# A change to a kernel

A Trainium2 kernel in raw Bass. Each change is traced through the code before it is run; then its result is given, and at the end why.

## The inputs

From the reference program:

~~~python
D_MODEL = 1024
BATCH = 1
SEQ = 128
DEPTH = 1
DEC_BATCH = 1
DEC_SEQ = 512
PAST_LEN = 128
GRID_W = 64
POOL_WIDTH = 512
POOL_GROUPS = 4
POOL_GROUP_DIM = POOL_WIDTH // POOL_GROUPS
POOL_WINDOWS = (2, 4, 8, 16)
N_RET_HEADS = 4
RET_DK = 128
RET_DV = 256
RET_QK_WIDTH = N_RET_HEADS * RET_DK
RET_V_WIDTH = N_RET_HEADS * RET_DV
IN_WIDTH = POOL_WIDTH + 2 * RET_QK_WIDTH + 2 * RET_V_WIDTH
RET_CHUNK = 128
N_BRANCHES = 2
N_EXPERTS = 16
EXPERT_FF = 2816
EC_CAPACITY_FACTOR = 2
ROPE_BASE = 10000.0
EPS = 1e-6
kernel_name = "hybrid_pool_retention_ec_moe_diffusion_step"
_drawn_inputs = setup_inputs
def setup_inputs(seed: int = 0) -> dict:
    key = jax.random.key(seed)
    ks = jax.random.split(key, 26)
    f32 = jnp.float32
    nrm = lambda k, shape, s: jax.random.normal(k, shape, f32) * s
    gamma0 = 1.0 - 2.0 ** (-5.0 - np.arange(N_RET_HEADS, dtype=np.float32))
    decay_init = jnp.asarray(np.log(-np.log(gamma0)).astype(np.float32))
    return {
        "x_prompt": nrm(ks[0], (BATCH, SEQ, D_MODEL), 1.0),
        "x_sample": nrm(ks[1], (DEC_BATCH, DEC_SEQ, D_MODEL), 1.0),
        "c": nrm(ks[2], (DEC_BATCH, D_MODEL), 1.0),
        "state_ret": nrm(ks[3], (DEC_BATCH, DEPTH, 2, N_RET_HEADS, RET_DK, RET_DV), 1.0),
        "c_ctx": nrm(ks[4], (D_MODEL,), 1.0),
        "w_ada": nrm(ks[5], (DEPTH, D_MODEL, 6 * D_MODEL), 0.5 * D_MODEL ** -0.5),
        "b_ada": nrm(ks[6], (DEPTH, 6 * D_MODEL), 0.02),
        "norm1_g": 1.0 + nrm(ks[7], (DEPTH, D_MODEL), 0.02),
        "w_in": nrm(ks[8], (DEPTH, D_MODEL, IN_WIDTH), D_MODEL ** -0.5),
        "w_pool": nrm(ks[9], (DEPTH, POOL_GROUPS, POOL_GROUP_DIM, POOL_GROUP_DIM), POOL_GROUP_DIM ** -0.5),
        "pool_scale": 1.0 + nrm(ks[10], (DEPTH, POOL_WIDTH), 0.02),
        "w_pool_out": nrm(ks[11], (DEPTH, POOL_WIDTH, D_MODEL), POOL_WIDTH ** -0.5),
        "ret_decay": decay_init[None, None, :] + nrm(ks[12], (DEPTH, 2, N_RET_HEADS), 0.05),
        "ret_gn_g": 1.0 + nrm(ks[13], (DEPTH, RET_V_WIDTH), 0.02),
        "w_ret_out": nrm(ks[14], (DEPTH, RET_V_WIDTH, D_MODEL), RET_V_WIDTH ** -0.5),
        "w_branch_gate": nrm(ks[15], (DEPTH, D_MODEL, N_BRANCHES * D_MODEL), D_MODEL ** -0.5),
        "b_branch_gate": nrm(ks[16], (DEPTH, N_BRANCHES * D_MODEL), 0.02),
        "w_out": nrm(ks[17], (DEPTH, D_MODEL, D_MODEL), D_MODEL ** -0.5),
        "norm2_g": 1.0 + nrm(ks[18], (DEPTH, D_MODEL), 0.02),
        "w_router": nrm(ks[19], (DEPTH, D_MODEL, N_EXPERTS), D_MODEL ** -0.5),
        "w_exp_gate": nrm(ks[20], (DEPTH, N_EXPERTS, D_MODEL, EXPERT_FF), D_MODEL ** -0.5),
        "w_exp_up": nrm(ks[21], (DEPTH, N_EXPERTS, D_MODEL, EXPERT_FF), D_MODEL ** -0.5),
        "w_exp_down": nrm(ks[22], (DEPTH, N_EXPERTS, EXPERT_FF, D_MODEL), EXPERT_FF ** -0.5),
        "final_norm_g": 1.0 + nrm(ks[23], (D_MODEL,), 0.02),
    }
def setup_inputs(seed=0):
    import zlib
    import numpy as np
    out = dict(_drawn_inputs(seed))
    spreads = {}
    factors = {'pool_scale': 8.0,
     'ret_gn_g': 8.0,
     'b_branch_gate': 8.0,
     'norm2_g': 8.0,
     'final_norm_g': 2.907}
    for name, (base, spread) in spreads.items():
        noise = np.random.default_rng([zlib.crc32(name.encode()), seed]).standard_normal(out[name].shape)
        drawn = base * np.exp(spread * noise) if base else spread * noise
        out[name] = __import__('jax').numpy.asarray(drawn.astype(out[name].dtype))
    for name, factor in factors.items():
        out[name] = (out[name] * factor).astype(out[name].dtype)
    return out
~~~

## The kernel

This version passes the check below. Parts that the changes do not touch are left out, as marked.

~~~python
import numpy as np
import concourse.bass as bass
from concourse import mybir
from contextlib import ExitStack
F32 = mybir.dt.float32
F32R = mybir.dt.float32r
I32 = mybir.dt.int32
U32 = mybir.dt.uint32
ALU = mybir.AluOpType
ACT = mybir.ActivationFunctionType
AX = mybir.AxisListType
P = 128
D = 1024
KT = D // P
L_S, L_P = 512, 128
NS = L_S // P
NT = NS + 1
T = L_S + L_P
# ... lines 19 to 24 left out
NE = 16
FF = 2816
C_S, C_P = 2 * L_S // NE, 2 * L_P // NE
# ... lines 28 to 41 left out
FH = FF // 2
Q = P // 4
NX = 3
FC = FH // 4
# ... lines 46 to 52 stand in the diff
UP_BANK = (5, 6, 7)
FN = FC // 2
STEP = (("g", 0), ("d", 0), ("g", 1), ("d", 1), ("g", 2), ("d", 2), ("d", 3), ("g", 3), ("u", 0), ("u", 1), ("u", 2), ("u", 3))
POS = {piece: t for t, piece in enumerate(STEP)}
# ... lines 57 to 61 left out
AHEAD = 6
SPARE_END = L_P + Q - C_P
# ... lines 64 to 124 left out
    on = [[("on", h - 1, u)] if h else [] for u in range(3)]
# ... lines 126 to 132 left out
    for kind in ("q", "k"):
# ... lines 134 to 157 left out
    for kind in ("q", "k"):
# ... lines 159 to 164 left out
    for lt in ORDER:
# ... lines 166 to 173 left out
class Plan:
    def __init__(self, units, banks):
        self.at = {u: i for i, (u, _) in enumerate(units)}
        self.engine = [e for _, e in units]
        self.banks = banks
        self.n = len(units)
    def bank(self, u):
# ... lines 181 to 199 left out
def build(nc, x_prompt, x_sample, c, state_ret, c_ctx, w_ada, b_ada, norm1_g, w_in, w_pool, pool_scale,
# ... lines 201 to 203 left out
    with ctx:
        base = 16512
        def at(name, offset, shape, dt=F32):
            return nc.alloc_sbuf_tensor_at(name, shape, dt, offset=base + offset)
        A, X, CC, RT, HT, M0 = 0, 45056, 65536, 116736, 141312, 174080
# ... lines 209 to 258 left out
        small = misc("small", [P, 64])
        wr_sb = misc("wr_sb", [P, KT, NE])
        wp_sb = misc("wp_sb", [P, 4, P])
        dead = place[0]
# ... lines 263 to 284 left out
        ring = [at(f"ring{i}", o, [P, PIECE]) for i, o in enumerate(
# ... lines 286 to 302 left out
        top_v = at("top_v", dead + 30816, [NE, NX * Q])
        top_i = at("top_i", dead + 31200, [NE, CAP], U32)
        top_f = at("top_f", dead + 31584, [NE, NX * Q])
        x_g, xs_t = at("x_g", dead, [P, NX, DC]), at("xs_t", dead + 3072, [P, NX, KT * Q])
# ... lines 307 to 328 stand in the diff
        gate_p = at("gate_p", dead + 30496, [P, FTH, Q // 2])
        low, high, minus_high = kpow[:, 4:5], kpow[:, 5:6], kpow[:, 6:7]
        def unit(u):
            both = xu_a[:, :, 2 * u:2 * u + 2, :] if u < 8 else xu_b[:, :, 2 * u - 16:2 * u - 14, :]
# ... lines 333 to 335 left out
        bank = [ctx.enter_context(nc.psum_tensor(f"bank{i}", [P, 512], F32)) for i in range(8)]
        ada_ps = bank[7]
        h2_dram = nc.dram_tensor("h2_scratch", (T + Q - C_P, D), F32, kind="Internal").ap()
        acc_dram = nc.dram_tensor("acc_scratch", (T + Q - C_P, D), F32, kind="Internal").ap()
        h2_rows, acc_rows, ys_rows, yp_rows = (
            d.rearrange("t (c w) -> (t c) w", c=4) for d in (h2_dram, acc_dram, y_sample[0], y_prompt[0]))
        ada_dram = nc.dram_tensor("ada_scratch", (96, P), F32, kind="Internal").ap()
        def sem(name):
            return ctx.enter_context(nc.semaphore(name))
# ... lines 345 to 354 left out
        s_x2, s_fg = sem("s_x2done"), sem("s_fg")
        s_ms, s_sqrt, s_rstd, s_xn = sem("s_ms"), sem("s_sqrt"), sem("s_rstd"), sem("s_xn")
# ... lines 357 to 364 left out
        s_state, s_outst, s_stdma = sem("s_state"), sem("s_outst"), sem("s_stdma")
        s_mv, s_osq, s_on = sem("s_mv"), sem("s_osq"), sem("s_on")
# ... lines 367 to 373 stand in the diff
        s_mixfree = sem("s_mixfree")
        dve_step, act_step = sem("dve_step"), sem("act_step")
        s_sh2, s_lg = sem("s_sh2"), sem("s_lg")
        wo_full, wo_read = sem("wo_full"), sem("wo_read")
        s_h2, s_h2w, s_acc = sem("s_h2"), [sem(f"s_h2w{i}") for i in range(NT)], sem("s_acc")
        s_rmax, s_rexp, s_aff = sem("s_rmax"), sem("s_rexp"), sem("s_aff")
# ... lines 380 to 385 stand in the diff
        s_up2, s_upt, x_dve, x_act, s_xn2 = (sem(n) for n in ("s_up2", "s_upt", "x_dve", "x_act", "s_xn2"))
        s_hold = sem("s_hold")
        s_topp, s_xp, s_gath0 = sem("s_topp"), sem("s_xp"), sem("s_gath0")
# ... lines 389 to 394 stand in the diff
            r0 = SPARE_END + lt * P if lt < NS else 0
            return slice(r0, r0 + P)
# ... lines 397 to 414 left out
        def landed(n):
# ... lines 416 to 419 left out
        def load_vectors(eng, first, last):
            row = 0
            for i, v in enumerate((c[0], c_ctx, norm1_g[0], norm2_g[0], ret_gn_g[0], pool_scale[0],
                                   b_branch_gate[0], b_ada[0])):
                n = v.shape[0] // P
                if first <= i < last:
                    dst, landed = (cond_rows[row:row + n, :], s_cond) if i < 2 else (vec_rows[row - 16:row - 16 + n, :], s_vec)
# ... lines 427 to 430 left out
        def _(sp):
# ... lines 432 to 454 left out
            for n in range(11, len(BLOCKS)):
# ... lines 456 to 460 left out
                else:
                    sp.wait_ge(w_lo_done, NTH[left])
# ... lines 463 to 465 left out
            def gate_up(s, slot, up, i, e, half, ahead):
                sp.wait_ge(e_used, s + 1)
                src = (w_exp_gate, w_exp_up)[up][0, ahead:NE][expert_at(e)].rearrange("a (p k) f -> p (a k) f", k=KT)\
                    [:, 2 * i:2 * i + 2, (1 - half) * FH:(2 - half) * FH]
                sp.dma_start(ring[slot][:, 0:2 * FH].rearrange("p (k f) -> p k f", f=FH), src).then_inc(e_landed[slot], 16)
            def down(s, slot, i, e, half):
                sp.wait_ge(e_used, s + 1)
                src = w_exp_down[0, expert_at(e), (1 - half) * FH:(2 - half) * FH, :].rearrange("a (p f) d -> p (a f d)", f=FTH)\
                    [:, DOWN_AT[i] * D:(DOWN_AT[i] + DOWN_N[i]) * D]
                sp.dma_start(ring[slot][:, 0:DOWN_N[i] * D], src).then_inc(e_landed[slot], 16)
            def step(s, e, half, e_down):
                for t in range(RING):
                    slot = (FIRST + t) % RING
                    if half and t == EARLY - FIRST:
                        for lt in range(NT):
                            sp.wait_ge(s_h2w[lt], 16)
                    kind, i = STEP[t]
                    if kind == "d":
                        down(s + t, slot, i, e_down, 1 - half)
# ... lines 485 to 502 stand in the diff
        def _(pool):
# ... lines 504 to 517 left out
            ):
                pool.dma_start(dst, src).then_inc(s_const, 16)
# ... lines 520 to 618 left out
            for d in (h2_dram, acc_dram):
                pool.dma_start(d[L_P:SPARE_END, :], x_prompt[0, 0:Q - C_P, :]).then_inc(s_spare, 16)
# ... lines 621 to 627 left out
                pool.dma_start(x2[:, lt, :], x_dram(lt)).then_inc(s_x2in[lt], 16)
# ... lines 629 to 645 stand in the diff
            for cnd in range(2):
                for q in range(4):
                    pool.dma_start(g2_q[q * Q:(q + 1) * Q, cnd, :].rearrange("p (j q) -> p j q", j=2),
                                   ada_row(5, cnd)[:, 2 * q:2 * q + 2, :].to_broadcast([Q, 2, P])).then_inc(s_g2, 16)
# ... lines 650 to 661 stand in the diff
            hold()
            def expert(e):
# ... lines 664 to 668 left out
                pool.wait_ge(e_rows, NX * e + NX)
# ... lines 670 to 674 left out
            pool.wait_ge(e_comb, STEPS)
            pool.dma_start(fg_b[:], final_norm_g.rearrange("(a n) -> a n", a=1).to_broadcast([P, D])).then_inc(s_fg, 16)
            for q in range(4):
# ... lines 678 to 692 stand in the diff
            src = tr(("t", kind, lt))
            dst = (q_t if kind == "q" else k_t)[:, :, lt * P:(lt + 1) * P]
            nc.scalar.activation(dst, src[:, :].rearrange("p (a b) -> p a b", a=H), ACT.Copy).then_inc(tr_read["act"], 1)
        def on_t(h, u, tr):
            n = 2 if u < 2 else 1
            src = tr(("on", h, u))[:, 0:n * DV].rearrange("p (t a b) -> p a t b", t=n, a=2)
            dst = o_t[:, 2 * h:2 * h + 2, 2 * u * P:(2 * u + n) * P].rearrange("p a (t b) -> p a t b", t=n)
            nc.scalar.activation(dst, src, ACT.Copy).then_inc(tr_read["act"], 1)
        @block.scalar
        def _(act):
            steps = [0]
            def tick(ins):
                steps[0] += 1
                ins.then_inc(act_step, 1)
                act.wait_ge(act_step, steps[0])
            load_vectors(act, 0, 8)
            def split(nth):
# ... lines 710 to 712 left out
                act.wait_ge(*landed(INDEX[b]))
# ... lines 714 to 857 left out
            for b in MAIN:
# ... lines 859 to 866 left out
                for cc in range(4 if kind == "po" else 2):
                    for f in range(2):
# ... lines 869 to 890 left out
                        elif kind in ("sr", "sp"):
# ... lines 892 to 895 left out
                            dst, b0 = (mix, 8) if kind == "sr" else (sig_p, 0)
# ... lines 897 to 953 left out
            def evictions(r):
# ... lines 955 to 966 left out
                for c in range(4):
                    rows = slice(c * Q, c * Q + Q // 2)
                    nc.scalar.activation(silu_g[rows, 2, :], bank[1][rows, 0:FC], ACT.Copy).then_inc(e_evict, 1)
# ... lines 970 to 974 left out
            def up_copy(r):
                act.wait_ge(e_used, RING * r + RING + FIRST + RING)
                nc.scalar.activation(silu_g[:, 2, :], bank[UP_BANK[2]][:, 0:FC], ACT.Copy).then_inc(s_up2, 1)
            def even_step(e):
# ... lines 979 to 985 left out
                for j in range(2):
                    ins = nc.scalar.activation(xs_t[:, 2, :].rearrange("p (k t) -> p k t", t=Q)[:, :, j * Q // 2:(j + 1) * Q // 2],
                                               half, ACT.Copy)
                ins.then_inc(e_xt, 2)
            def odd_step(e):
# ... lines 991 to 1000 stand in the diff
                even_step(e)
                odd_step(e)
            evictions(STEPS - 2)
            silu(STEPS - 2)
# ... lines 1005 to 1024 stand in the diff
            def tick(ins):
                steps[0] += 1
                ins.then_inc(dve_step, 1)
                dve.wait_ge(dve_step, steps[0])
# ... lines 1029 to 1131 left out
            def rotate(s):
                kind, lt = "qk"[s // NT], s % NT
                dve.wait_ge(acc_read["act"], ACT_READ[kind, lt])
                if kind == "q":
                    if lt >= 2:
                        dve.wait_ge(tr_full, TR.full(("t", "q", lt - 2)))
                    dst = q_rope[:, lt % 2, :]
                else:
                    dst = k_n[:, lt, :]
# ... lines 1141 to 1198 left out
            def moments(h, u):
                tiles = range(2 * u, min(2 * u + 2, NT))
# ... lines 1201 to 1205 left out
                for lt in tiles:
                    done = s_mv
                    if u < 2:
                        steps[0] += 1
                        done = dve_step
# ... lines 1211 to 1325 left out
            def softmax(group, lo, n):
# ... lines 1327 to 1332 left out
                dve.wait_ge(s_rexp, group + 1)
                tick(nc.vector.reduce_sum(a, rows, AX.X))
                tick(nc.vector.reciprocal(b, a))
                nc.vector.tensor_tensor(rows, rows, b.unsqueeze(2).to_broadcast([P, n, NE]), ALU.mult).then_inc(s_aff, 1)
            def top_k(group, cap, c0):
                dve.wait_ge(tr_read["act"], TR_ACT["af", group, 0])
# ... lines 1339 to 1352 left out
            residual(2)
            second_norm(2)
# ... lines 1355 to 1360 stand in the diff
            own = ident[0:NE, NE - 1:NE]
            nc.vector.tensor_scalar(top_v[:, CAP:], top_v[:, C_S:CAP], own, None, ALU.mult)
            nc.vector.scalar_tensor_tensor(out=top_f[:, CAP:], in0=top_f[:, C_S:CAP], scalar=own,
                                           in1=edge[0:NE, 4, :], op0=ALU.mult, op1=ALU.add).then_inc(s_topp, 1)
# ... lines 1365 to 1370 stand in the diff
                nc.vector.tensor_copy(gate_all[:, :, x0:x1].rearrange("p e x -> p x e"), src).then_inc(gate_out, 1)
            def transpose_rows(x, dst=xs_t):
                return nc.vector.transpose(dst[:, x, :].rearrange("p (k t) -> p k t", k=KT),
                                           x_g[:, x, :].rearrange("p (r k) -> p k r", k=KT))
# ... lines 1375 to 1381 stand in the diff
            softmax(1, 0, NS)
            top_k(0, C_S, 0)
            dve.wait_ge(s_top, CAP // 8)
            nc.vector.tensor_copy(top_f[:, 0:C_S], top_i[:, 0:C_S]).then_inc(s_top, 1)
            lists(0, 0, 2, e_idx, s_idx)
# ... lines 1387 to 1393 stand in the diff
                ins.then_inc(s_xn2, 1)
# ... lines 1395 to 1404 left out
            def piece_sums(r, i, first, last):
                slot = (FIRST + POS["g", i]) % RING
                dve.wait_ge(e_landed[slot], 16 * r + (16 if slot >= FIRST else 32))
                w = ring[slot][:, 0:2 * FH].rearrange("p (k c n f) -> p k c n f", k=2, c=4, n=2)
                for j in range(first, last):
                    k, n, kk, nn, sign = SUMS[j]
                    nc.vector.tensor_tensor(sums[:, (N_SUM * i + j) % SUM_SLOTS], w[:, k, :, n, :], w[:, kk, :, nn, :],
                                            ALU.add if sign > 0 else ALU.subtract).then_inc(sums_done, 1)
            def gate_done(r, i):
                dve.wait_ge(e_used, RING * r + RING + FIRST + POS["g", i] + 1)
# ... lines 1415 to 1425 left out
            def combine(r):
# ... lines 1427 to 1453 left out
                nc.vector.tensor_tensor(gate_p[:], turned[:, :, 0:Q // 2], turned[:, :, Q // 2:], ALU.add).then_inc(e_comb, 1)
            def hidden(r, out):
                for x in range(2):
# ... lines 1457 to 1459 left out
                    nc.vector.tensor_tensor(hid[:, x, :], silu_g[:, x, :], bank[UP_BANK[x]][:, 0:FC], ALU.mult).then_inc(e_mul, 1)
                for x in range(2):
                    dve.wait_ge(e_mul, 2 * r + x + 4)
                    nc.vector.transpose(out[:, :, x * Q:(x + 1) * Q],
                                        hid[:, x, :].rearrange("p (r f) -> p f r", f=FTH)).then_inc(e_hid, 1)
# ... lines 1465 to 1469 left out
                nc.vector.tensor_tensor(out[:, :, 2 * Q:].rearrange("p f (j t) -> p f j t", j=2),
                                        turned.rearrange("p f (j t) -> p f j t", j=2),
# ... lines 1472 to 1478 stand in the diff
            tick(nc.vector.tensor_tensor(first, part[0], part[1], ALU.add))
            tick(nc.vector.tensor_tensor(first, first, part[2], ALU.add))
            tick(nc.vector.tensor_tensor(first, first, part[3], ALU.add))
# ... lines 1482 to 1486 left out
            dve.wait_ge(s_acc, 16 * NT)
# ... lines 1488 to 1490 left out
            def products(i):
                for x in range(NX):
                    dve.wait_ge(e_silu if x < 2 else e_comb, x % 2 + 1)
                    nc.vector.tensor_tensor(hid[:, x, :], silu_g[:, x, :], bank[UP_BANK[x]][:, 0:FC], ALU.mult).then_inc(e_mul, 1)
            def hidden_transpose(i, out):
                for x in range(NX):
                    dve.wait_ge(e_mul, NX * i + x + 1)
                    nc.vector.transpose(out[:, :, x * Q:(x + 1) * Q],
                                        hid[:, x, :].rearrange("p (r f) -> p f r", f=FTH)).then_inc(e_hid, 1)
            def scaled(dst, x):
                return nc.vector.scalar_tensor_tensor(
# ... lines 1502 to 1508 stand in the diff
                    scaled(out_rows[:, x, :], x).then_inc(e_out, 1)
            def rows_second(e):
                nc.vector.tensor_copy(idx_scatter[:].unsqueeze(1), idx_all[:, expert_at(e), :]).then_inc(e_idx, 1)
                for x in range(NX):
                    scaled(hid[:, x, 0:DC], x).then_inc(e_out, 1)
                for x in range(NX):
                    dve.wait_ge(e_out, 2 * NX * e + NX + x + 1)
                    nc.vector.tensor_tensor(out_rows[:, x, :], out_rows[:, x, :], hid[:, x, 0:DC], ALU.add).then_inc(e_rows, 1)
            def down_done(r):
                dve.wait_ge(e_used, RING * r + RING + FIRST + POS["d", 3] + 1)
            def even_step(e):
                nc.vector.tensor_copy(idx_gather[:].unsqueeze(1), idx_all[:, expert_at(e + 1), :]).then_inc(e_idx, 1)
# ... lines 1521 to 1529 left out
            def odd_step(e):
# ... lines 1531 to 1533 left out
                dve.wait_ge(e_rows, NX * e + NX)
                combine(2 * e + 1)
# ... lines 1536 to 1545 stand in the diff
            products(0)
            hidden_transpose(0, hid_t)
            with dve.Fori(0, NE - 1) as e:
                even_step(e)
                odd_step(e)
            done = 2 * NX * (NE - 1)
            step_sums(STEPS - 2)
            down_done(STEPS - 2)
# ... lines 1554 to 1581 stand in the diff
            def acc(u):
# ... lines 1583 to 1594 left out
            def ada(b):
                n = INDEX["ada", b]
                pe.wait_ge(*landed(n))
# ... lines 1598 to 1867 left out
            def router(i):
                lt = ORDER[i]
                pe.wait_ge(tr_read["act"], TR_READ_H2[lt])
                for k in range(KT):
                    ins = mm(bank[LG_BANK[lt]][:, lt * NE:(lt + 1) * NE], h2_t[:, i % 2, k * P:(k + 1) * P], wr_sb[:, k, :],
                             start=k == 0, stop=k == KT - 1)
                    if i == 3 and k == 0:
                        ins.then_inc(e_used, EARLY - 3)
                ins.then_inc(s_lg, 1)
            def aff_transpose(group, tiles):
                pe.wait_ge(s_aff, 2 - group)
                o = tr(("af", group, 0))
                for lt in tiles:
                    ins = transpose(o[0:NE, (lt % NS) * P:(lt % NS + 1) * P], aff[:, lt, :])
                    if lt == 0:
                        ins.then_inc(e_used, RING - EARLY)
                ins.then_inc(tr_full, 1)
            def spread(unit, top, tiles):
                o = tr(unit)
                for x in tiles:
                    for c in range(4):
# ... lines 1889 to 1901 stand in the diff
                pe.wait_ge(w_lo_done, NTH["wo", j])
                for i in range(2):
                    if j == 0:
                        wo_banks(i)
                    for kk in range(2):
                        if i == 0:
                            pe.wait_ge(s_glo, 24 + 2 * (2 * j + kk + 1))
                        for z in range(3):
                            for c in range(2):
# ... lines 1911 to 1913 left out
                                elif j == 3 and kk == 1 and z + i + c == 0:
                                    ins.then_inc(e_used, 1)
# ... lines 1916 to 1938 left out
            h2_transpose(4)
# ... lines 1940 to 1947 stand in the diff
                prompt_rows(t)
            def keep_warm(n):
                for i in range(n):
                    mm(bank[3][0:Q, 0:P], ident[:, 0:Q], ident[:, 0:P], start=True, stop=True)
# ... lines 1952 to 1958 stand in the diff
                w = ring[slot][:, 0:DOWN_N[i] * D].rearrange("p (f d) -> p f d", d=D)
                for j in range(DOWN_N[i]):
                    f = DOWN_AT[i] + j
                    for x in range(NX):
                        for c in range(4):
                            ins = mm(bank[5 + x // 2][c * Q:(c + 1) * Q, x % 2 * DC:(x % 2 + 1) * DC],
                                     hid_t[:, f, x * Q:(x + 1) * Q], w[:, j, c * DC:(c + 1) * DC],
                                     start=f == 0 and x != 1, stop=f == FTH - 1, skip_group_check=True)
                ins.then_inc(e_used, 1)
            def gate(r, i, slot):
# ... lines 1969 to 1980 left out
                ins.then_inc(e_used, 1)
            def up(i, slot):
                w = ring[slot][:, 0:2 * FH].rearrange("p (k f) -> p k f", f=FH)
                for x in range(NX) if i else reversed(range(NX)):
                    for kk in range(2):
                        k = 2 * i + kk
                        for c in range(4):
                            ins = mm(bank[UP_BANK[x]][c * Q:(c + 1) * Q, 0:FC], xs_t[:, x, k * Q:(k + 1) * Q],
                                     w[:, kk, c * FC:(c + 1) * FC], start=k == 0, stop=k == KT - 1)
                    if i == 3 and x < 2:
# ... lines 1991 to 1998 stand in the diff
                    kind, i = STEP[t]
# ... lines 2000 to 2006 left out
                    if (kind, i) == ("u", 0):
                        pe.wait_ge(e_xt, r + 2)
                        pe.wait_ge(e_out, NX * r + NX)
                    pe.wait_ge(e_landed[slot], 16 * r + (16 if slot >= FIRST else 32))
                    if kind == "g":
                        gate(r, i, slot)
                    elif kind == "d":
# ... lines 2014 to 2021 stand in the diff
                w = ring[slot][:, 0:DOWN_N[i] * D].rearrange("p (f d) -> p f d", d=D)
                for j in range(DOWN_N[i]):
                    f = DOWN_AT[i] + j
                    for c in range(4):
# ... lines 2026 to 2046 stand in the diff
           + [(k, 0, T, 2 * k + 2) for k in range(2, KT)])
# ... lines 2048 to 2088 left out
~~~

## The check

Each version is built for the chip and then run in the instruction-level simulator with its race detector on. The run must end, and the outputs must be finite and agree with the reference within bounds. A version can fail by a data race, a semaphore race, a deadlock, NaN or inf, wrong values, a read of memory that it has not written, or a refusal by the build. The simulator fills memory that was never written with NaN and refuses most reads of bytes that still belong to an earlier tile. The race detector takes semaphore waits and drains, with what follows from them, as order. Queue order serves between TensorE's matmuls and transposes, except in the row-tile case below; on another engine it does not order a compute instruction's write after an earlier compute instruction's read, whatever the distance. It also counts as data races, when nothing orders them, two engines on one PSUM bank and 32-partition quadrant, reads included; two matmuls from different row tiles of one tiling mode into one bank and quadrant; and two Pool instructions in which different Q7 cores both read or both write the same 16 partitions, the cores being counted from each operand's start partition. A wait on an engine's compute instruction covers its earlier compute instructions. Most reads of SBUF or PSUM bytes last written under another tensor's name are refused, padding included.

## Change 1, to the kernel above

~~~diff
--- before.py
+++ after.py
@@ -46,7 +46,11 @@
 DC = D // 4
 RING = 12
 STEPS = 2 * NE
-FIRST = 8
+FIRST = 6
+EARLY_PIECES = (("g", 0), ("g", 1), ("u", 0), ("u", 1), ("u", 2), ("u", 3), ("g", 2), ("g", 3))
+Y_ORDER = (4, 0, 1, 2, 3)
+ROW_ORDER = (2, 0, 1)
+NI = 6
 PIECE = 3 * D
 DOWN_AT, DOWN_N = (0, 3, 6, 9), (3, 3, 3, 2)
 EARLY = 9
@@ -307,22 +311,23 @@
         silu_g, hid = at("silu_g", dead + 6144, [P, NX, FC]), at("hid", dead + 10368, [P, NX, FC])
         hid_t, hid_last = at("hid_t", dead + 14592, [P, FTH, NX * Q]), at("hid_last", dead + 18816, [P, FTH, NX * Q])
         g2_q, out_rows = at("g2_q", dead + 23040, [P, 2, DC]), at("out_rows", dead + 25088, [P, NX, DC])
-        idx_all = at("idx_all", dead + 31968, [P, NE, NX], I32)
+        idx_all = at("idx_all", dead + 32544, [P, NE, NI], I32)
         gate_all = at("gate_all", dead + 32160, [P, NE, NX])
         gate_cur = at("gate_cur", dead + 32352, [P, NX])
-        idx_gather = at("idx_gather", dead + 32384, [P, NX], I32)
-        idx_scatter = at("idx_scatter", dead + 32416, [P, NX], I32)
+        idx_gather = at("idx_gather", dead + 32384, [P, NI], I32)
+        idx_scatter = at("idx_scatter", dead + 32416, [P, NI], I32)
         warm_idx, warm_rows = at("warm_idx", dead + 32448, [16, 1], I32), at("warm_rows", dead + 25856, [16, P])
         fg_b = at("fg_b", A + 36864, [P, D])
-        assert dead + 32544 <= 229344 - base, dead
+        assert dead + 32928 <= 229344 - base, dead
         y_tile = at("y_tile", A + 40960, [P, NT, D])
         y_sq = at("y_sq", dead + 6144, [P, D])
         fg_q = at("fg_q", dead + 28160, [P, DC])
         same_row = at("same_row", dead + 31232, [P, P])
         idx_last = at("idx_last", dead + 32480, [P, 2], I32)
         sums = at("sums", A + 36864, [P, SUM_SLOTS, 4, FN])
+        extra = [at(f"extra{i}", A + 36864 + 12288 * i, [P, PIECE]) for i in range(2)]
         own_low = at("own_low", A + 59392, [P, 2, FN])
-        xu_a, xu_b = at("xu_a", 12288 + 8192, [P, KT // 2, 16, Q // 2]), at("xu_b", 98304 + 11264, [P, KT // 2, 4, Q // 2])
+        xu_a, xu_b = at("xu_a", 98304 + 8192, [P, KT // 2, 16, Q // 2]), at("xu_b", 122880 + 11264, [P, KT // 2, 4, Q // 2])
         xs_n = at("xs_n", 171008, [P, NX, KT * Q])
         v_pair, own_sum, v_back = (at(n, dead + 18816 + 1408 * i, [P, 2, FN]) for i, n in enumerate(("v_pair", "own_sum", "v_back")))
         v_both = at("v_both", dead + 29184, [P, FN])
@@ -367,7 +372,7 @@
         s_adar, s_adaw, s_bc = sem("s_adar"), sem("s_adaw"), sem("s_bc")
         s_gsil, s_gmul, s_ghi, s_glo = sem("s_gsil"), sem("s_gmul"), sem("s_ghi"), sem("s_glo")
         acc_read["state"], acc_read["product"] = s_state, s_gmul
-        s_outr = sem("s_outr")
+        s_outr, s_outp = sem("s_outr"), sem("s_outp")
         s_last, s_row, s_rsq, s_rsum, s_rroot, s_rfin = (sem(n) for n in ("s_last", "s_row", "s_rsq", "s_rsum", "s_rroot", "s_rfin"))
         s_pool, s_pooled = sem("s_pool"), sem("s_pooled")
         s_x2in = [sem(f"s_x2in{i}") for i in range(NT)]
@@ -380,6 +385,7 @@
         s_top, s_idx = sem("s_top"), sem("s_idx")
         e_landed = [sem(f"e_landed{i}") for i in range(RING)]
         e_used = sem("e_used")
+        x_landed, e_extra = [sem("x_landed0"), sem("x_landed1")], sem("e_extra")
         e_silu, e_mul, e_hid, e_xt, e_rows = (sem(n) for n in ("e_silu", "e_mul", "e_hid", "e_xt", "e_rows"))
         s_spare = sem("s_spare")
         sums_done, e_comb, e_evict, e_pair, e_up = (sem(n) for n in ("sums_done", "e_comb", "e_evict", "e_pair", "e_up"))
@@ -389,6 +395,8 @@
         e_out, e_idx, e_gath, s_g2 = sem("e_out"), sem("e_idx"), sem("e_gath"), sem("s_g2")
         s_warm, s_zero, s_eps, s_fin, s_y, s_out = sem("s_warm"), sem("s_zero"), sem("s_eps"), [sem(f"s_fin{i}") for i in range(NT)], sem("s_y"), sem("s_out")
         block = ctx.enter_context(nc.Block())
+        def early_piece(t):
+            return (ring[t], e_landed[t]) if t < FIRST else (extra[t - FIRST], x_landed[t - FIRST])
         def x_dram(lt):
             return x_sample[0, lt * P:(lt + 1) * P, :] if lt < NS else x_prompt[0]
         def scratch_rows(lt):
@@ -485,18 +493,19 @@
                     else:
                         gate_up(s + t, slot, int(kind == "u"), i, e, half, 1 - half)
             for t in range(FIRST):
-                gate_up(t, t, t // 4, t % 4, 0, 0, 0)
+                gate_up(t, t, int(EARLY_PIECES[t][0] == "u"), EARLY_PIECES[t][1], 0, 0, 0)
             with sp.Fori(0, NE - 1) as e:
                 step(2 * RING * e + FIRST, e, 1, e)
                 step(2 * RING * e + FIRST + RING, e, 0, e)
             step(2 * RING * (NE - 1) + FIRST, NE - 1, 1, NE - 1)
             for i in range(4):
-                down(STEPS * RING - 4 + i, FIRST + i, i, NE - 1, 1)
-            for lt in range(NT):
-                sp.wait_ge(s_y, lt + 1)
+                down((STEPS - 1) * RING + FIRST + i, FIRST + i, i, NE - 1, 1)
+            for j, lt in enumerate(Y_ORDER):
+                sp.wait_ge(s_y, j + 1)
                 dst = y_sample[0, lt * P:(lt + 1) * P, :] if lt < NS else y_prompt[0]
-                sp.dma_start(dst, y_tile[:, lt, :]).then_inc(s_out, 16)
-            sp.wait_ge(s_out, 16 * NT)
+                sp.dma_start(dst, y_tile[:, lt, :]).then_inc(s_out if lt < NS else s_outp, 16)
+            sp.wait_ge(s_out, 16 * NS)
+            sp.wait_ge(s_outp, 16)
             sp.wait_ge(s_outr, 16 * NX)
             sp.wait_ge(s_stdma, 16 * 2 * H)
         @block.gpsimd
@@ -629,17 +638,28 @@
             def gather_rows(idx, x, landed):
                 pool.indirect_dma_start(x_g[:, x, :], None, h2_rows, bass.IndirectOffsetOnAxis(idx[:, x:x + 1], 0))\
                     .then_inc(landed, 16)
+            def prompt_slots(c):
+                return slice(c * Q, c * Q + C_P)
+            def gather_prompt(idx, source):
+                for c in range(4):
+                    pool.indirect_dma_start(x_g[prompt_slots(c), 2, :], None, source,
+                                            bass.IndirectOffsetOnAxis(idx[0:C_P, 2 + c:3 + c], 0)).then_inc(e_gath, 16)
             for i, lt in enumerate(ORDER):
                 if i == NT - 1:
                     pool.wait_ge(s_spare, 32)
                     pool.wait_ge(s_h2w[NS], 16)
                     pool.wait_ge(tr_read["dve"], TR_DVE["ix", 1, 0])
-                    pool.indirect_dma_start(x_g[:, 2, :], None, h2_rows[0:4 * SPARE_END],
-                                            bass.IndirectOffsetOnAxis(idx_all[:, 0, 2:3], 0)).then_inc(e_gath, 16)
+                    gather_prompt(idx_all[:, 0, :], h2_rows[0:4 * SPARE_END])
                 pool.wait_ge(s_h2, 2 * i + 2)
                 pool.dma_start(acc_dram[scratch_rows(lt), :], x2[:, lt, :]).then_inc(s_acc, 16)
                 pool.dma_start(h2_dram[scratch_rows(lt), :], h2[:, i % 2, :]).then_inc(s_h2w[lt], 16)
             pool.wait_ge(s_acc, 16 * NT)
+            for t in range(FIRST, 8):
+                dst, landed = early_piece(t)
+                i = EARLY_PIECES[t][1]
+                pool.dma_start(dst[:, 0:2 * FH].rearrange("p (k f) -> p k f", f=FH),
+                               w_exp_gate[0, 0].rearrange("(p k) f -> p k f", k=KT)[:, 2 * i:2 * i + 2, FH:2 * FH])\
+                    .then_inc(landed, 16)
             for lt in range(NT):
                 pool.wait_ge(s_h2w[lt], 16)
             pool.wait_ge(tr_full, TR.full(("h2", ORDER[-1], 1)))
@@ -650,12 +670,16 @@
             def hold():
                 nc.gpsimd.tensor_tensor(small[:, 62:64], kpow[:, 0:2], kpow[:, 0:2], ALU.add).then_inc(s_hold, 1)
             def gather(idx):
-                for x in range(NX):
+                for x in range(2):
                     gather_rows(idx, x, e_gath)
+                gather_prompt(idx, h2_rows)
             def scatter():
-                for x in range(NX):
+                for x in range(2):
                     pool.indirect_dma_start(acc_rows, bass.IndirectOffsetOnAxis(idx_scatter[:, x:x + 1], 0), out_rows[:, x, :],
                                             None, compute_op=ALU.add).then_inc(s_acc, 16)
+                for c in range(4):
+                    pool.indirect_dma_start(acc_rows, bass.IndirectOffsetOnAxis(idx_scatter[0:C_P, 2 + c:3 + c], 0),
+                                            out_rows[prompt_slots(c), 2, :], None, compute_op=ALU.add).then_inc(s_acc, 16)
             pool.wait_ge(e_idx, 1)
             gather_rows(idx_all[:, 0, :], 0, s_gath0)
             gather_rows(idx_all[:, 0, :], 1, e_gath)
@@ -678,15 +702,19 @@
                 pool.dma_start(fg_q[q * Q:(q + 1) * Q, :],
                                final_norm_g.rearrange("(a n) -> a n", a=4)[q:q + 1, :].to_broadcast([Q, DC])).then_inc(s_fg, 16)
             pool.wait_ge(e_xt, 2 * NE)
-            pool.wait_ge(s_acc, 16 * NT + 16 * NX * (NE - 1))
-            for lt in range(NT):
-                pool.dma_start(y_tile[:, lt, :], acc_dram[scratch_rows(lt), :]).then_inc(s_fin[lt], 16)
+            pool.wait_ge(s_acc, 16 * NT + 16 * NI * (NE - 1))
             for x in range(NX):
                 pool.indirect_dma_start(x_g[:, x, :], None, acc_rows, bass.IndirectOffsetOnAxis(idx_all[:, NE - 1, x:x + 1], 0))\
                     .then_inc(e_gath, 16)
-            pool.wait_ge(s_out, 16 * NT)
-            for x in range(NX):
-                pool.wait_ge(s_rfin, x + 1)
+            pool.wait_ge(e_landed[FIRST + 3], 16 * STEPS)
+            for lt in Y_ORDER:
+                pool.dma_start(y_tile[:, lt, :], acc_dram[scratch_rows(lt), :]).then_inc(s_fin[lt], 16)
+            for j, x in enumerate(ROW_ORDER):
+                if j == 0:
+                    pool.wait_ge(s_outp, 16)
+                else:
+                    pool.wait_ge(s_out, 16 * NS)
+                pool.wait_ge(s_rfin, j + 1)
                 rows, idx = (ys_rows, idx_last[:, x:x + 1]) if x < 2 else (yp_rows, idx_all[:, NE - 1, x:x + 1])
                 pool.indirect_dma_start(rows, bass.IndirectOffsetOnAxis(idx, 0), out_rows[:, x, :], None).then_inc(s_outr, 16)
         def qk_t(kind, lt, tr):
@@ -991,10 +1019,10 @@
                 evictions(2 * e + 1)
                 silu(2 * e + 1)
                 up_copy(2 * e + 1)
-            act.wait_ge(e_used, RING + 3)
+            act.wait_ge(e_used, RING + 1)
             act.wait_ge(e_xt, 2)
             unit_copies(None, xs_t)
-            act.wait_ge(e_used, RING + 4)
+            act.wait_ge(e_extra, 2)
             for x in range(NX):
                 nc.scalar.activation(silu_g[:, x, :], bank[x][:, 0:FC], ACT.Silu).then_inc(e_silu if x < 2 else e_comb, 1)
             with act.Fori(0, NE - 1) as e:
@@ -1005,20 +1033,34 @@
             up_copy(STEPS - 2)
             nc.scalar.activation(small[:, 60:61], small[:, 46:47], ACT.Sqrt).then_inc(s_sqrt, 1)
             act.wait_ge(e_hid, NX * STEPS)
-            for lt in range(NT):
+            def y_root(j):
+                lt = Y_ORDER[j]
                 act.wait_ge(s_fin[lt], 16)
                 nc.scalar.activation(y_sq[:], y_tile[:, lt, :], ACT.Square, accum_out=small[:, lt:lt + 1])\
                   .then_inc(act_step, 1)
-                act.wait_ge(act_step, NT + lt + 1)
+                act.wait_ge(act_step, NT + j + 1)
                 nc.scalar.activation(small[:, 16 + lt:17 + lt], small[:, lt:lt + 1], ACT.Sqrt, bias=small[:, 46:47],
                                      scale=1.0 / D).then_inc(s_sqrt, 1)
-            for x in range(NX):
-                act.wait_ge(s_row, x + 1)
-                nc.scalar.activation(y_sq[:, x * DC:(x + 1) * DC], out_rows[:, x, :], ACT.Square,
+            def row_square(j):
+                x = ROW_ORDER[j]
+                act.wait_ge(s_row, j + 1)
+                nc.scalar.activation(hid[:, x, 0:DC], out_rows[:, x, :], ACT.Square,
                                      accum_out=small[:, 5 + x:6 + x]).then_inc(s_rsq, 1)
-                act.wait_ge(s_rsum, x + 1)
+            def row_root(j):
+                x = ROW_ORDER[j]
+                act.wait_ge(s_rsum, j + 1)
                 nc.scalar.activation(small[:, 8 + x:9 + x], bank[UP_BANK[x]][:, 0:1], ACT.Sqrt, bias=small[:, 46:47],
                                      scale=1.0 / D).then_inc(s_rroot, 1)
+            row_square(0)
+            row_square(1)
+            row_root(0)
+            y_root(0)
+            row_square(2)
+            row_root(1)
+            y_root(1)
+            row_root(2)
+            for j in range(2, NT):
+                y_root(j)
         @block.vector
         def _(dve):
             steps = [0]
@@ -1355,6 +1397,7 @@
             softmax(0, NS, 1)
             residual(3)
             second_norm(3)
+            nc.vector.memset(x_g[:, 2, :], 0.0)
             top_k(1, C_P, C_S)
             dve.wait_ge(s_top, C_P // 8)
             tick(nc.vector.tensor_copy(top_f[:, C_S:CAP], top_i[:, C_S:CAP]))
@@ -1365,6 +1408,8 @@
             def lists(group, x0, x1, index_out, gate_out):
                 src = tr(("ix", group, 0))[:, x0 * NE:x1 * NE].rearrange("p (x e) -> p x e", e=NE)
                 base = kpow[:, 2 + (group == 0):3 + (group == 0)]
+                for c in range(1, 4) if group else ():
+                    nc.vector.tensor_scalar(idx_all[:, :, 2 + c], src[:, 0, :], 4.0, float(c), ALU.mult, ALU.add)
                 nc.vector.tensor_scalar(idx_all[:, :, x0:x1].rearrange("p e x -> p x e"), src, 4.0, base,
                                         ALU.mult, ALU.add).then_inc(index_out, 1)
                 src = tr(("ga", group, 0))[:, x0 * NE:x1 * NE].rearrange("p (x e) -> p x e", e=NE)
@@ -1375,7 +1420,7 @@
             residual(4)
             lists(1, 2, 3, tr_read["dve"], tr_read["dve"])
             second_norm(4)
-            dve.wait_ge(e_gath, 16)
+            dve.wait_ge(e_gath, 64)
             tick(transpose_rows(2))
             own_x = xs_t[:, 2, :].rearrange("p (k t) -> p k t", k=KT)
             nc.vector.tensor_copy(own_x[:, :, Q // 2:], own_x[:, :, 0:Q // 2]).then_inc(s_xp, 1)
@@ -1387,7 +1432,7 @@
             src = tr(("ix", 0, 0))[:, 0:2 * NE].rearrange("p (x e) -> p x e", e=NE)[:, :, NE - 1]
             nc.vector.tensor_scalar(idx_last[:], src, 4.0, kpow[:, 2:3], ALU.mult, ALU.add)
             def x_transpose(e):
-                dve.wait_ge(e_gath, 16 * NX * e + 32)
+                dve.wait_ge(e_gath, 16 * NI * e + 80)
                 dve.wait_ge(e_xt, 2 * e)
                 for x in range(NX):
                     ins = transpose_rows(x, xs_n)
@@ -1472,7 +1517,7 @@
                                         gate_p[:].unsqueeze(2).to_broadcast([P, FTH, 2, Q // 2]), ALU.mult).then_inc(e_hid, 1)
             dve.wait_ge(s_gath0, 16)
             transpose_rows(0)
-            dve.wait_ge(e_gath, 32)
+            dve.wait_ge(e_gath, 80)
             transpose_rows(1).then_inc(e_xt, 2)
             part = [ident[:, c * Q:(c + 1) * Q] for c in range(4)]
             first = same_row[:, 0:Q]
@@ -1502,7 +1547,7 @@
                     out=dst, in0=bank[5 + x // 2][:, x % 2 * DC:(x % 2 + 1) * DC], scalar=gate_cur[:, x:x + 1],
                     in1=g2_q[:, x // 2, :], op0=ALU.mult, op1=ALU.mult)
             def rows_first(e):
-                dve.wait_ge(s_acc, 16 * NT + 16 * NX * e)
+                dve.wait_ge(s_acc, 16 * NT + 16 * NI * e)
                 nc.vector.tensor_copy(gate_cur[:].unsqueeze(1), gate_all[:, expert_at(e), :]).then_inc(s_idx, 1)
                 dve.wait_ge(s_idx, e + 2)
                 for x in range(NX):
@@ -1536,10 +1581,11 @@
                 next_sums(2 * e + 2)
                 piece_sums(2 * e + 2, 1, 0, 2)
                 hidden(2 * e + 1, hid_t)
-            dve.wait_ge(e_used, RING + 3)
+            dve.wait_ge(e_used, RING + 1)
             nc.vector.memset(unit(V5)[:, :, Q // 2:], 0.0)
             nc.vector.memset(unit(V6)[:, :, 0:Q // 2], 0.0)
             unit_sums(xs_t, 1)
+            dve.wait_ge(e_extra, 2)
             next_sums(0)
             piece_sums(0, 1, 0, 2)
             dve.wait_ge(e_used, RING + FIRST)
@@ -1554,28 +1600,39 @@
             rows_first(NE - 1)
             combine(STEPS - 2)
             hidden(STEPS - 2, hid_last)
-            dve.wait_ge(s_fg, 16 * 5)
-            for lt in range(NT):
-                dve.wait_ge(s_sqrt, 2 * NT + 1 + lt + 1)
+            def y_scale(j):
+                lt = Y_ORDER[j]
+                dve.wait_ge(s_sqrt, 2 * NT + 1 + j + 1)
                 tick(nc.vector.reciprocal(small[:, 24 + lt:25 + lt], small[:, 16 + lt:17 + lt]))
                 nc.vector.scalar_tensor_tensor(out=y_tile[:, lt, :], in0=y_tile[:, lt, :], scalar=small[:, 24 + lt:25 + lt],
                                                in1=fg_b[:], op0=ALU.mult, op1=ALU.mult).then_inc(s_y, 1)
-            dve.wait_ge(e_gath, 16 * NX * NE + 32)
+            def row_sum(j):
+                x = ROW_ORDER[j]
+                dve.wait_ge(s_last, j + 1)
+                nc.vector.scalar_tensor_tensor(out=hid[:, x, 0:DC], in0=bank[x][:, 0:DC], scalar=gate_cur[:, x:x + 1],
+                                               in1=g2_q[:, x // 2, :], op0=ALU.mult, op1=ALU.mult).then_inc(e_out, 1)
+                dve.wait_ge(e_rows, NX * (NE - 1) + x + 1)
+                dve.wait_ge(e_out, done + NX + j + 1)
+                nc.vector.tensor_tensor(out_rows[:, x, :], out_rows[:, x, :], hid[:, x, 0:DC], ALU.add).then_inc(s_row, 1)
+            def row_scale(j):
+                x = ROW_ORDER[j]
+                dve.wait_ge(s_rroot, j + 1)
+                tick(nc.vector.reciprocal(small[:, 11 + x:12 + x], small[:, 8 + x:9 + x]))
+                nc.vector.scalar_tensor_tensor(out=out_rows[:, x, :], in0=out_rows[:, x, :], scalar=small[:, 11 + x:12 + x],
+                                               in1=fg_q[:], op0=ALU.mult, op1=ALU.mult).then_inc(s_rfin, 1)
+            dve.wait_ge(s_fg, 16 * 5)
+            dve.wait_ge(e_gath, 16 * NI * (NE - 1) + 80 + 16 * NX)
             for x in range(NX):
                 dve.wait_ge(e_out, done + x + 1)
                 nc.vector.tensor_tensor(out_rows[:, x, :], out_rows[:, x, :], x_g[:, x, :], ALU.add).then_inc(e_rows, 1)
             dve.wait_ge(e_hid, NX * STEPS)
-            for x in range(NX):
-                dve.wait_ge(s_last, x + 1)
-                nc.vector.scalar_tensor_tensor(out=hid[:, x, 0:DC], in0=bank[x][:, 0:DC], scalar=gate_cur[:, x:x + 1],
-                                               in1=g2_q[:, x // 2, :], op0=ALU.mult, op1=ALU.mult).then_inc(e_out, 1)
-                dve.wait_ge(e_rows, NX * (NE - 1) + x + 1)
-                dve.wait_ge(e_out, done + NX + x + 1)
-                nc.vector.tensor_tensor(out_rows[:, x, :], out_rows[:, x, :], hid[:, x, 0:DC], ALU.add).then_inc(s_row, 1)
-                dve.wait_ge(s_rroot, x + 1)
-                tick(nc.vector.reciprocal(small[:, 11 + x:12 + x], small[:, 8 + x:9 + x]))
-                nc.vector.scalar_tensor_tensor(out=out_rows[:, x, :], in0=out_rows[:, x, :], scalar=small[:, 11 + x:12 + x],
-                                               in1=fg_q[:], op0=ALU.mult, op1=ALU.mult).then_inc(s_rfin, 1)
+            for j in range(NX):
+                row_sum(j)
+            row_scale(0)
+            for j in range(NT):
+                y_scale(j)
+            row_scale(1)
+            row_scale(2)
         @block.tensor
         def _(pe):
             mm = nc.tensor.matmul
@@ -1889,13 +1946,14 @@
                         ins = mm(o[c * Q:(c + 1) * Q, x * NE:(x + 1) * NE], top[:, x * Q:(x + 1) * Q], ident[0:NE, 0:NE],
                                  start=True, stop=True)
                 ins.then_inc(tr_full, 1)
-            def gate_up(up, i, slot, tiles):
-                w = ring[slot][:, 0:2 * FH].rearrange("p (k f) -> p k f", f=FH)
+            def gate_up(t, tiles):
+                kind, i = EARLY_PIECES[t]
+                w = early_piece(t)[0][:, 0:2 * FH].rearrange("p (k f) -> p k f", f=FH)
                 for kk in range(2):
                     k = 2 * i + kk
                     for x in tiles:
                         for c in range(4):
-                            ins = mm(bank[UP_BANK[x] if up else x][c * Q:(c + 1) * Q, 0:FC], xs_t[:, x, k * Q:(k + 1) * Q],
+                            ins = mm(bank[UP_BANK[x] if kind == "u" else x][c * Q:(c + 1) * Q, 0:FC], xs_t[:, x, k * Q:(k + 1) * Q],
                                      w[:, kk, c * FC:(c + 1) * FC], start=k == 0, stop=k == KT - 1)
                 return ins
             for j in range(4):
@@ -1940,8 +1998,8 @@
             router(4)
             aff_transpose(0, range(NS))
             def prompt_rows(t):
-                pe.wait_ge(e_landed[t], 16)
-                gate_up(t // 4, t % 4, t, (2,))
+                pe.wait_ge(early_piece(t)[1], 16)
+                gate_up(t, (2,))
             pe.wait_ge(wo_read, 2 * NT)
             pe.wait_ge(s_xp, 1)
             for t in range(AHEAD):
@@ -1952,7 +2010,7 @@
             pe.wait_ge(s_top, CAP // 8 + 1)
             spread(("ix", 0, 0), top_f, (0, 1))
             spread(("ga", 0, 0), top_v, (0, 1))
-            for t in range(AHEAD, FIRST):
+            for t in range(AHEAD, 8):
                 keep_warm(1 + t - AHEAD)
                 prompt_rows(t)
             def down(i, slot):
@@ -1991,8 +2049,8 @@
                         ins.then_inc(e_up, 1)
                 ins.then_inc(e_used, 1)
             pe.wait_ge(e_xt, 1)
-            for t in range(FIRST):
-                gate_up(t // 4, t % 4, t, (0, 1)).then_inc(e_used, 1)
+            for t in (0, 1, 6, 7, 2, 3, 4, 5):
+                gate_up(t, (0, 1)).then_inc(e_used if t < FIRST else e_extra, 1)
             with pe.Fori(0, STEPS - 1) as r:
                 for t in range(RING):
                     slot = (FIRST + t) % RING
@@ -2014,8 +2072,9 @@
                         down(i, slot)
                     else:
                         up(i, slot)
-            def row_sums(x):
-                pe.wait_ge(s_rsq, x + 1)
+            def row_sums(j):
+                x = ROW_ORDER[j]
+                pe.wait_ge(s_rsq, j + 1)
                 mm(bank[UP_BANK[x]][:, 0:1], same_row[:], small[:, 5 + x:6 + x], start=True, stop=True).then_inc(s_rsum, 1)
             def down_last(x, i):
                 slot = FIRST + i
@@ -2026,21 +2085,17 @@
                         ins = mm(bank[x][c * Q:(c + 1) * Q, 0:DC], hid_last[:, f, x * Q:(x + 1) * Q],
                                  w[:, j, c * DC:(c + 1) * DC], start=f == 0, stop=f == FTH - 1)
                 return ins
-            for i in range(2):
+            for i in range(3):
                 pe.wait_ge(e_landed[FIRST + i], 16 * STEPS)
                 for x in range(NX):
                     if i == 0:
                         pe.wait_ge(e_hid, NX * (STEPS - 1) + x + 1)
                     down_last(x, i)
-            for x in range(NX):
-                for i in range(2, 4):
-                    if x == 0:
-                        pe.wait_ge(e_landed[FIRST + i], 16 * STEPS)
-                    ins = down_last(x, i)
-                    if x and i == 2:
-                        row_sums(x - 1)
-                ins.then_inc(s_last, 1)
-            row_sums(NX - 1)
+            pe.wait_ge(e_landed[FIRST + 3], 16 * STEPS)
+            for x in ROW_ORDER:
+                down_last(x, 3).then_inc(s_last, 1)
+            for j in range(NX):
+                row_sums(j)
 N_CONST = 6
 A1_SH, A1_SC = 256, 288
 H_UNITS = ([(0, 0, L_S, 1), (1, 0, L_S, 2), (0, L_S, T, 3), (1, L_S, T, 4)]
~~~

### Trace

1. Hunks in order.
 - Constants: FIRST 8→6, plus EARLY_PIECES, Y_ORDER, ROW_ORDER, NI=6.
 - SBUF: idx_all moved and widened; idx_gather and idx_scatter widened; `extra` added; xu_a and xu_b moved.
 - Semaphores: s_outp, x_landed, e_extra.
 - Helper early_piece.
 - SP: early loads, last four downs, output order.
 - Pool: prompt gathers and scatters split in four, extra loads, last gathers and output order.
 - ACT: waits RING+1 and e_extra, new tail order.
 - DVE: memset of x_g, index columns, e_gath and s_acc counts, e_extra wait, new tail.
 - PE: early pieces by table, order 0,1,6,7,2..5, last downs.

2. Ring accounting. PE increments e_used for t in 0,1,2,3,4,5 only, so it ends at 12+6=18=RING+FIRST. SP piece s waits for e_used ≥ s+1. The first step starts at s=6 on slot 6 and needs 7; the releases before it sum to 3+6=9, then 12. Its t=3 (EARLY-FIRST) is slot 9, so the h2w waits still precede slots 9 to 11. At t=6, s=12 on slot 0 needs 13, which is early piece 0 used. The order 0,1,(6,7),2..5 keeps slots 0 to 5 monotone. The last step starts at 24*15+6=366 and ends at 377. The downs use 31*12+6+i = 378..381, slots 6 to 9. e_landed[6] gets 31+1=32 loads, matching `16 * STEPS`. The ring closes.

3. Landed counts. Slots 0 to 5 get one early load, so PE's `32` for slot < FIRST holds. Slots 6 and 7 get none, because early_piece sends t=6,7 to `extra` with x_landed. prompt_rows waits on `early_piece(t)[1], 16`. The Pool source FH:2*FH is half 0, as SP's `(1 - half) * FH`. Pieces g2 and g3 agree with the table.

4. Do the extras overwrite live bytes? They cover A+36864..61440. x2 is 5*4096=20480 bytes, and Pool loads only after `pool.wait_ge(s_acc, 16 * NT)`, so the DMA reads of x2 are complete; the s_h2 waits put the norms before. Who last used 36864..45056 is in left-out lines. Later writers there are sums and own_low. DVE now has `dve.wait_ge(e_extra, 2)` before next_sums(0), after PE read both extras for tiles 0,1; the prompt matmuls are earlier on PE. fg_b and y_tile come far later.

5. xu_a at 98304+8192 is 4096 bytes and needs a slot that later holds only d3 (8192 bytes). d3 has POS 6, slot (6+6)%12=0, where it was slot 2. The old 12288 and the old wait RING+3 match slot 2; the new RING+1 matches slot 0 at 98304. Early piece 0 (11264 bytes) overlaps it, and both ACT and DVE wait for RING+1 first. xu_b at 122880+11264 must lie behind a gate or up piece of 11264 bytes. The offset list of ring is left out, so its slot number cannot be fixed; slot 7 would carry d0, and slots 6 and 8 receive last downs. This stays open.

6. Early banks. PE finishes g0,g1,g2,g3 for x=0,1 before incrementing e_extra to 2, and x=2 was finished in prompt_rows. ACT's Silu of banks 0 to 2 waits for exactly that. The ups go to banks 5,6,7 and finish at RING+FIRST, which DVE waits for before products(0). Within a bank, k ascends in both orders, with start at k==0.

7. Index space. idx_all needs 16*6*4=384 bytes: 32544..32928. idx_scatter 32416..32440 ends below warm_idx 32448; idx_last is 32480..32488. The assert is dead+32928 ≤ 212832; dead is not printed, so the space total cannot be formed.

8. Index values. For partitions 0..15, column 2 is 4r+0 and columns 3,4,5 are 4r+c from `src[:, 0, :], 4.0, float(c)`. gather_prompt uses 2+c into partitions c*32..c*32+16, the quarter c of the row. These are the old values. The new tensor_scalars precede the one that increments tr_read, which Pool waits for. All 128 partitions of all six columns are written, so the copies to idx_gather read no NaN.

9. Spare rows of x_g[:,2]: only 64 partitions are gathered. `nc.vector.memset(x_g[:, 2, :], 0.0)` writes the rest, and Pool's later wait on DVE covers it. After transposing, these are columns Q/2.. of each block, replaced by `own_x[:, :, Q // 2:]` or by ACT's two half copies. So expert 15's duplicate slots still get equal results, which matters because the last output writes all 128 rows of x=2. The last gather there is full width. Could the memset hit live bytes at dead+2048..3072? Earlier tenants are in left-out lines; it runs after second_norm(3), earlier than the old first write. It stays a risk.

10. Gather counts. The first gather gives 64 and DVE waits for 64; x=1 makes 80; each expert adds 96. `16 * NI * e + 80` for e=1 is 176=80+96. The last is 80+96*15+48=1568, the printed wait. Could the x=1 gather fill the first wait? It follows e_idx from DVE, after that wait.

11. Scatter counts: 80+96e in rows_first, and 80+96*15 before the last gathers. Prompt and sample rows are disjoint, and each c is a different quarter row, so the four prompt accumulates name bytes distinct from each other's and from those of the sample accumulates. out_rows and idx_scatter are rewritten only after the s_acc wait. Lines 664 to 668 and 670 to 674 hold Pool's other waits and are left out.

12. Tail on DVE, PE and ACT. e_out is 90+3, then +j+1; the wait `done + NX + j + 1` fits. e_rows for x=2 waits for 48, all three adds. PE increments s_last in order 2,0,1, and DVE reads bank x while PE writes another bank. row_sums(j) writes banks 7,5,6 after s_rsq, while ACT reads an earlier one. row_square writes hid[:,x] after s_row covers DVE's read. y_sq ends at dead+10240, below hid at 10368.

13. Deadlock? ACT: squares 0,1; root 0; y_root(0); square 2. DVE makes all three row_sum calls before row_scale(0), so every s_row arrives. PE's row_sums need only s_rsq. y_root needs s_fin, whose loads wait for e_landed[9], and SP issues that after e_used 382, reached in round 30. s_sqrt and act_step counts use j. The chain ends.

14. Outputs. lt=4 goes first on s_outp, and Pool's x=2 scatter waits for s_outp 16 and s_rfin 1, which is row_scale(0) with x=2. x=0,1 wait for s_out 64. SP waits for both and for s_outr 48.

15. Forecast: every printed count agrees. The riskiest printed access is the extra load over x2 and later sums, closed by the s_acc and `e_extra, 2` waits. Unseen are the slot of xu_b and the former tenant under the memset; a failure there would be a data race or a refused read of bytes last written under another tensor's name. A pass is the more likely result.

Verdict before the run: it passes the check (chance of passing: 70 in 100).

### Result

The version passed the check. It also gave the right result on a Trainium2 chip.

## Why change 1 passed

A near version failed with a data race:

~~~text
RaceCondition: Single-core race (core 0)
READ(x_g_160) without proper synchronization with prior op WRITE(x_g_160) that updates e_gath to 96, but this READ only waited on e_gath >= 80. The prior op is SDMA packets on SWDGE queue 0 (qPoolDynamic) engines 0,1,2,3,4,5,6,7,8,9,10,11,12,13,14,15 (#65 on engine 0).
Prior Instruction I-882 :  PL DMACopy out=[dt.float32@x_g_160_set:[[768, 128], [1, 256]]] in=[dt.float32@h2_scratch_set:[[256, 2624], [1, 256]], dt.int32@idx_gather_171_set:[[6, 128], [1, 1]], R[Pool_last_index_880]] queue=qPoolDynamic mode=Copy oob_is_err=True cce_op=AluOpType.bypass single_packet=False ant_dge_precooked=False  update:S[e_gath]+=16
[cut]
~~~

From that version to this one:

~~~diff
--- before.py
+++ after.py
@@ -1433,5 +1433,5 @@
             nc.vector.tensor_scalar(idx_last[:], src, 4.0, kpow[:, 2:3], ALU.mult, ALU.add)
             def x_transpose(e):
-                dve.wait_ge(e_gath, 16 * NI * e + 80 - 16 * NI)
+                dve.wait_ge(e_gath, 16 * NI * e + 80)
                 dve.wait_ge(e_xt, 2 * e)
                 for x in range(NX):
~~~

The place most easily broken is the gather count. Change 1 turns three gathers per expert into six: `for x in range(2)` adds 32 to `e_gath`, and `gather_prompt(idx, h2_rows)` adds 4 × 16 = 64. Before the loop the count is 64 for the prompt rows plus 16 for `x=1`, since `x=0` goes to `s_gath0`. The next expert's rows are therefore complete only at 80 + 96 = 176, which `dve.wait_ge(e_gath, 16 * NI * e + 80)` demands at e=1.

The near version subtracts `16 * NI` and demands 80, a value reached before those gathers start. Its message names exactly this: the DMA into `x_g` that "updates e_gath to 96" is the first of the six (80 + 16, offset 0 in `x_g`), and the read "only waited on e_gath >= 80".

The deciding rule is the Trainium skill's: a DMA's data has landed only when its full increment has arrived. For DMAs in flight together on one semaphore, a wait on it proves this only at the total of all increments up to and including theirs, and the printed wait equals that total. The detector's message agrees with the rule: a wait for 80 does not cover the DMA that updates `e_gath` to 96. Stale rows on a chip from the near version would be a real hazard, but that was not run.

The trace in hindsight. Step 10 decided it: it counts 64, 80, then 96 per expert, and checks 176 at e=1 and 80 + 1440 + 48 = 1568 at the end; all recount correctly. 

Among the steps resting on left-out lines or inference are 4 (the place of `x2`, earlier users of 36864..45056), 5 (slot 0 at 98304, the slot under `xu_b`), 8 (the `kpow` values behind "the old values"), 9 (former tenant under the memset) and 11 (Pool's other waits). The pass settles for the simulator that the `xu_b` placement, the memset and the space total do no harm. Step 15 ranks the extra load as riskiest; the near run shows that the gather wait was at least as exposed.

To carry over. When a change alters how many DMAs feed one semaphore per round, recompute every wait on it as the start offset plus the full increments of all rounds up to the data read. Check too that the wait exceeds the value reached before that round's first DMA.
